# A change to a kernel

A Trainium2 kernel in raw Bass for eight cores. Each change is traced through the code before it is run; then its result is given, and at the end why.

## The inputs

From the reference program:

~~~python
D_MODEL = 2048
BATCH = 4
SEQ = 2048
DEPTH = 1
D_MIX = D_MODEL
HEAD_DIM = 64
D_ATTN = D_MIX // 2
N_Q_HEADS = D_ATTN // HEAD_DIM
N_KV_HEADS = 2
Q_PER_KV = N_Q_HEADS // N_KV_HEADS
D_KV = N_KV_HEADS * HEAD_DIM
WINDOW = 128
BLOCK = WINDOW
D_SGU = D_MIX - D_ATTN
SGU_GROUPS = 8
SGU_GROUP_DIM = D_SGU // SGU_GROUPS
CHUNK = 128
D_IN = D_ATTN + 2 * D_KV + D_ATTN + 3 * D_SGU
EPS = 1e-6
def setup_inputs(seed: int = 0) -> dict:
    key = jax.random.key(seed)
    ks = jax.random.split(key, 14)
    f32 = jnp.float32
    x = jax.random.normal(ks[0], (BATCH, SEQ, D_MODEL), f32)
    c = jax.random.normal(ks[1], (BATCH, D_MODEL), f32)
    norm_g = 1.0 + 0.05 * jax.random.normal(ks[2], (DEPTH, D_MODEL), f32)
    w_ada = 0.5 * D_MODEL ** -0.5 * jax.random.normal(ks[3], (DEPTH, D_MODEL, 3 * D_MODEL), f32)
    b_ada = 0.02 * jax.random.normal(ks[4], (DEPTH, 3 * D_MODEL), f32)
    w_in = D_MODEL ** -0.5 * jax.random.normal(ks[5], (DEPTH, D_MODEL, D_IN), f32)
    attn_sinks = 0.5 * jax.random.normal(ks[6], (DEPTH, N_Q_HEADS), f32)
    sgu_ln_g = 1.0 + 0.05 * jax.random.normal(ks[7], (DEPTH, D_SGU), f32)
    sgu_ln_b = 0.02 * jax.random.normal(ks[8], (DEPTH, D_SGU), f32)
    sgu_w = CHUNK ** -0.5 * jax.random.normal(ks[9], (DEPTH, SGU_GROUPS, CHUNK, CHUNK), f32)
    sgu_b = 1.0 + 0.1 * jax.random.normal(ks[10], (DEPTH, SGU_GROUPS, CHUNK), f32)
    w_out = D_MIX ** -0.5 * jax.random.normal(ks[11], (DEPTH, D_MIX, D_MODEL), f32)
    final_g = 1.0 + 0.05 * jax.random.normal(ks[12], (D_MODEL,), f32)
    return {"x": x, "c": c, "norm_g": norm_g, "w_ada": w_ada, "b_ada": b_ada,
            "w_in": w_in, "attn_sinks": attn_sinks, "sgu_ln_g": sgu_ln_g,
            "sgu_ln_b": sgu_ln_b, "sgu_w": sgu_w, "sgu_b": sgu_b, "w_out": w_out,
            "final_g": final_g}
~~~

## The kernel

This version passes the check below. Parts that the changes do not touch are left out, as marked.

~~~python
import numpy as np
import concourse.bass as bass
import concourse.mybir as mybir
from concourse.bass_utils import run_bass_kernel_spmd
F32 = mybir.dt.float32
BF16 = mybir.dt.bfloat16
U32 = mybir.dt.uint32
ALU = mybir.AluOpType
AF = mybir.ActivationFunctionType
AX = mybir.AxisListType
D = 2048
T = 1024
TH = T + 128
NB = 8
D_IN = 5376
EPS = 1e-6
NCORES = 8
NEG = -1e30
Q0, U0, K0, V0, V1, GA0, VS0, GS0, OUT0 = 0, 8, 16, 17, 18, 19, 27, 35, 43
NU = 32
SC0, SH0, CO0, GT0 = 0, 4, 8, 13
SHM, COM, GTM = 4, 5, 6
SHIFT_AT = {12: 4, 14: 5, 16: 6}
GATE_AT = {23: 0, 28: 1, 30: 2, 33: 3}
OUTS = [(b, h) for h in range(2) for b in range(3)] + [(b, h) for b in range(3, 8) for h in range(2)]
FIN = [max(j for j, o in enumerate(OUTS) if o[0] == b) for b in range(8)]
MIX_AT = {42: 0, 43: 1, 44: 2, 47: 3, 49: 4, 51: 5, 53: 6, 55: 7}
PARTS = [(j, g) for j in range(3) for g in (0, 2, 1, 3, 4, 5, 6, 7)] + [(3, g) for g in (2, 3, 0, 4, 5, 1, 6, 7)]
SUMS = [(j, g) for j, g in PARTS if g >= 2]
def alike(i):
    return sum((SUMS[k][0] == 0) == (SUMS[i][0] == 0) for k in range(i))
def unit(i):
    half, r = i // 16, i % 16
    return r // 4, 4 * half + r % 4
STEP_POS = [(int(20.5 + 0.7 * k), int((20.5 + 0.7 * k) % 1 * 16)) for k in range(10)]
STEP_POS += [(VS0 + k, 15) for k in range(8)]
STEP_POS += [(int(35.8 + 0.78 * k), int((35.8 + 0.78 * k) % 1 * 16)) for k in range(10)]
STEP_POS += [(OUT0 + k, 15) for k in range(7)]
def steps(g, ends):
    return [k for k, (sg, kc) in enumerate(STEP_POS) if sg == g and (kc == 15) == ends]
def pr(g):
    return g % 2
def done(g):
    return g + 1 if g < 2 else g - 5
def build_nc():
    nc = bass.Bass("TRN2", target_bir_lowering=False)
    def din(name, shape):
        return nc.dram_tensor(name, list(shape), F32, kind="ExternalInput").ap()
    x_d = din("x", [TH, D])
    c_d = din("c", [D])
    ng_d = din("norm_g", [D])
    wada_d = din("w_ada", [D, 3 * D])
    bada_d = din("b_ada", [3 * D])
    win_d = din("w_in", [D, D_IN])
    sink_d = din("sinks", [16])
    lng_d = din("ln_g", [1024])
    lnb_d = din("ln_b", [1024])
    sw_d = din("sgu_w", [8, 128, 128])
    sb_d = din("sgu_b", [1024])
    wout_d = din("w_out", [D, D])
    fg_d = din("final_g", [D])
    mask_d = din("masks", [128, 3 * 128])
    y_d = nc.dram_tensor("y", [T, D], F32, kind="ExternalOutput").ap()
    def shaped(ap, dims):
        if len(dims) == 1:
            return ap
        names = "abcd"[:len(dims)]
        sizes = dict(zip(names, dims))
        return ap.rearrange("p (%s) -> p %s" % (" ".join(names), " ".join(names)), **sizes)
    def own(name, dims, dtype, parts=128):
        n = int(np.prod(dims))
        return shaped(nc.alloc_sbuf_tensor("sb_" + name, [parts, n], dtype)[:, :], dims)
    def arena(name, nbytes):
        return nc.alloc_sbuf_tensor(name, [128, nbytes // 4], F32)
    def part(ar, off, dims, dtype):
        n = int(np.prod(dims)) * (2 if dtype == BF16 else 4)
        base = ar[:, off // 4:(off + n) // 4]
        if dtype == BF16:
            base = base.bitcast(BF16)
        return shaped(base, dims)
# ... lines 81 to 85 left out
    hT = part(hT_a, 0, [16, TH], BF16)
    fg_bc = part(hT_a, 0, [D], F32)
    xd = [part(hT_a, 8192 + 8192 * i, [D], F32) for i in range(3)]
    tmp = [part(hT_a, 32768 + 2048 * i, [512], F32) for i in range(2)]
    qT_a = arena("qT", 16384)
    qT = part(qT_a, 0, [8, T], BF16)
    Wnat = part(qT_a, 0, [8, 128], F32)
    Wtmp = part(qT_a, 4096, [8, 128], F32)
    vn_a = arena("vn", 16384)
    vn = part(vn_a, 0, [8, 1024], BF16)
    sq = part(vn_a, 0, [D], BF16)
    bl = part(vn_a, 4096, [1024], F32)
    br = part(vn_a, 8192, [1024], F32)
    ring_a = arena("ring", 65536)
    ring = [part(ring_a, s * 16384, [16, 512], BF16) for s in range(4)]
    gate_a = arena("gatea", 8192)
    gate_bc = part(gate_a, 0, [D], F32)
    ring += [part(aT_a, 0, [16, 512], BF16), part(vn_a, 0, [16, 512], BF16), part(gate_a, 0, [16, 256], BF16)]
    acc = [part(aT_a, 16384 + 4096 * i, [T], F32) for i in range(4)] + [part(gate_a, 4096 * i, [T], F32) for i in range(2)]
    kdup = own("kdup", [2, TH], BF16)
    V = own("V", [9, 128], BF16)
    R = own("R", [8, 128], F32)
    WT = own("WT", [8, 128], BF16)
    P = own("P", [3, 4, 132], BF16)
    PTc = own("PTc", [2, 4, 128], BF16)
    PTp = own("PTp", [2, 4, 128], BF16)
    mrow_a = arena("mrow", 4096)
    modrow = part(mrow_a, 0, [2, 512], F32)
    tnh_a = arena("tnha", 4096)
    tnh = part(tnh_a, 0, [1024], F32)
    mixb = [part(mrow_a, 0, [1024], F32), tnh]
    ident = own("ident", [128], BF16)
    identf = own("identf", [128], F32)
    selmat = own("selmat", [128], F32)
    sel = own("sel", [5], F32)
    onec = own("onec", [1], F32)
    mcur = own("mcur", [128], F32)
    mjc = own("mjc", [128], BF16)
    mjp = own("mjp", [128], BF16)
    neg0 = own("neg0", [256], BF16)
    cact_a = arena("cacta", 1152)
    cact = part(cact_a, 0, [16, 36], BF16)
    sqo = part(cact_a, 0, [512], BF16)
    shc = own("shc", [16, 36], BF16)
    qb = own("qb", [8], F32)
    ub = own("ub", [8], F32)
    kb = own("kb", [2], F32)
    c16 = part(hT_a, 0, [128], F32)[0:16]
    b48 = part(hT_a, 512, [128], F32)[0:48]
# ... lines 135 to 141 left out
    geff = own("geff", [16], F32)
    ssq = own("ssq", [16], F32)
    rtmp = own("rtmp", [16], F32)
    rstd = own("rstd", [16], F32)
    fss = own("fss", [8, 4], F32)
    fsum = own("fsum", [8], F32)
    frt = own("frt", [8], F32)
    frs = own("frs", [8], F32)
    mhalf = own("mhalf", [1], F32)
    lnst = own("lnst", [8, 16], F32)
    sinkb = own("sinkb", [16], F32)
    hp = own("hp", [1], F32)
    nmax = own("nmax", [3, 4], F32)
    den = own("den", [3, 4], F32)
    rden = own("rden", [3, 4], F32)
    pp = [nc.alloc_psum_tensor("pp%d" % i, [128, 1024], F32) for i in range(4)]
    def pair(i):
        return pp[i][:, :]
    def pair_bf(i):
        return pp[i][:, :].bitcast(BF16).rearrange("p (c t) -> p c t", t=128)
    def bank(i, a=0, b=512, p=(0, 128)):
        return pp[i // 2][p[0]:p[1], (i % 2) * 512 + a:(i % 2) * 512 + b]
    SC = pp[2][:, :].rearrange("p (h k) -> p h k", h=4)
    PT = bank(6).bitcast(BF16)[:, 0:512].rearrange("p (h q) -> p h q", h=4)
    PV = bank(7, 0, 256)
    def sl(i, n=128):
        return slice(i * n, i * n + n)
    def sem(name):
        return nc.alloc_semaphore(name)
    d_c, d_cst, d_w, d_hp, d_gb, d_fg = sem("d_c"), sem("d_cst"), sem("d_w"), sem("d_hp"), sem("d_gb"), sem("d_fg")
    d_x = [sem("d_x%d" % i) for i in range(3)]
    d_ring = [sem("d_ring%d" % i) for i in range(7)]
    d_xd = [sem("d_xd%d" % i) for i in range(3)]
    d_od = [sem("d_od%d" % i) for i in range(3)]
    pe_su, pe_xt, pe_ada, pe_mt, pe_g = sem("pe_setup"), sem("pe_xt"), sem("pe_ada"), sem("pe_modt"), sem("pe_group")
    pe_S, pe_T, pe_PV, pe_mix, pe_sel, pe_o = sem("pe_scores"), sem("pe_ptrans"), sem("pe_pv"), sem("pe_mix"), sem("pe_gatesel"), sem("pe_out")
    act_gr, act_h = sem("act_gaterow"), sem("act_h")
    act_su, act_sq, act_ev, act_mr, act_t = sem("act_setup"), sem("act_sq"), sem("act_hT"), sem("act_modrow"), sem("act_tanh")
    act_q, act_u, act_hs, act_k, act_e, act_fs = sem("act_q"), sem("act_u"), sem("act_shift"), sem("act_k"), sem("act_exp"), sem("act_fsq")
    dve_su, dve_xn, dve_ev, dve_mod, dve_h = sem("dve_setup"), sem("dve_xn"), sem("dve_hT"), sem("dve_mod"), sem("dve_h")
    dve_q, dve_k, dve_v, dve_ga, dve_gs, dve_u = sem("dve_q"), sem("dve_k"), sem("dve_v"), sem("dve_ga"), sem("dve_gs"), sem("dve_u")
    dve_hs, dve_cb, dve_us = sem("dve_shift"), sem("dve_corr"), sem("dve_ugate")
    pe_sp, act_sp, dve_sp = sem("pe_part"), sem("act_part"), sem("dve_part")
    dve_bs, dve_ag, dve_ln, pool_gt, dve_mx = sem("dve_bnstats"), sem("dve_bnaggr"), sem("dve_ln"), sem("pool_gate"), sem("dve_mixadd")
    dve_cp, dve_max, dve_rd, act_n, dve_pt, dve_at = sem("dve_sel"), sem("dve_max"), sem("dve_rden"), sem("act_norm"), sem("dve_pt"), sem("dve_attn")
    dve_m, dve_a, dve_fr, dve_o = sem("dve_outmul"), sem("dve_resid"), sem("dve_fsum"), sem("dve_y")
    pool_su, pool_rt, pool_rs, pool_e, pool_ln = sem("pool_setup"), sem("pool_rtmp"), sem("pool_rstd"), sem("pool_eps"), sem("pool_lnrstd")
    pool_mix, pool_ml, pool_a, pool_ft, pool_fr = sem("pool_mix"), sem("pool_mixlast"), sem("pool_resid"), sem("pool_ftmp"), sem("pool_frstd")
    def wcol(dram, c0, n=512):
        return dram[:, c0:c0 + n].rearrange("(k p) n -> p k n", p=128)
    XD = ((act_sq, 9), (dve_xn, 9))
    tiles = [("sc0", 1, ()), ("q0", 0, ()), ("sc1", 3, ()), ("q1", 2, ()),
             ("sc2", 1, ((pe_ada, 1),)), ("sc3", 5, ((act_sq, 9), (pe_su, 4))), ("u0", 4, XD),
             ("u1", 3, ((pe_ada, 2),)), ("sh0", 1, ((pe_ada, 3),)), ("sh1", 5, ((pe_ada, 4),)),
             ("kv", 6, ((dve_sp, 36),)), ("sh2", 1, ((pe_ada, 5),)), ("sh3", 5, ((pe_ada, 6),)),
             ("ga0", 1, ((pe_ada, 7),)), ("ga1", 5, ((pe_ada, 8),)), ("g0", 0, ((pe_ada, 9),)),
             ("vs0", 3, ((pe_ada, 12),)), ("vs1", 2, ((pe_ada, 10),)), ("g1", 1, ((pe_g, done(GA0 + 3)),)),
             ("g2", 0, ((pe_ada, 14),)), ("gs0", 1, ((pe_ada, 15),)), ("g3", 0, ((pe_ada, 16),)),
             ("gs1", 0, ((pe_ada, 17),)), ("w0", 3, ((pe_g, done(GS0 - 1)),)), ("w1", 2, ((pe_g, done(GS0 - 1)),)),
             ("w2", 1, ((pe_g, done(GS0 + 3)),)), ("w3", 0, ((pe_g, done(OUT0 - 1)),))]
    QUARTERED = ("q0", "q1", "ga0")
    d_quarter = {name: [sem("d_%s_%d" % (name, j)) for j in range(4)] for name in QUARTERED}
    tile_at = {}
    uses = [0] * 7
# ... lines 206 to 222 left out
    def emptied(e, g):
# ... lines 224 to 237 left out
        elif g < GS0:
            e.wait_ge(dve_ln, g - VS0 + 1)
        elif g < OUT0:
            e.wait_ge(dve_gs, g - GS0 + 1)
        else:
            e.wait_ge(dve_m, 2 * (g - OUT0) + 2)
    def shifted(e, c):
        if c % 3 == 2:
            e.wait_ge(act_hs, c // 3 + 1)
        else:
            e.wait_ge(dve_hs, c + 1 - (c + 1) // 3)
    with nc.Block() as block:
        @block.sync
        def _(e):
            for b in range(9):
                if b >= 3:
                    e.wait_ge(act_sq, b - 2)
                    e.wait_ge(dve_xn, b - 2)
                e.dma_start(out=xs[b % 3], in_=x_d[sl(b), :]).then_inc(d_x[b % 3], 16)
                if b == 2:
                    e.dma_start(out=br[1:2, :], in_=sb_d.unsqueeze(0)).then_inc(d_cst, 16)
                    e.wait_ge(dve_su, 1)
                    e.dma_start(out=bl[0:1, :], in_=lnb_d.unsqueeze(0)).then_inc(d_cst, 16)
                    e.dma_start(out=hp, in_=mask_d[127:128, 0:1].partition_broadcast(128)).then_inc(d_hp, 16)
                    e.dma_start(out=sinkb, in_=sink_d.partition_broadcast(128)).then_inc(d_hp, 16)
            e.wait_ge(pe_ada, CO0 + 5)
            e.dma_start(out=gate_bc, in_=bada_d[2 * D:3 * D].partition_broadcast(128)).then_inc(d_gb, 16)
            e.wait_ge(pe_g, done(OUT0 - 1))
            for b in range(NB):
                if b >= 3:
                    e.wait_ge(d_od[b % 3], 16 * (b // 3))
                if b == 2:
                    e.wait_ge(d_ring[0], tile_at["w3"][1])
                e.dma_start(out=xd[b % 3], in_=x_d[sl(b + 1), :]).then_inc(d_xd[b % 3], 16)
                if b == 2:
                    e.dma_start(out=fg_bc, in_=fg_d.partition_broadcast(128)).then_inc(d_fg, 16)
                if b >= 2:
                    e.wait_ge(dve_o, b - 1)
                    e.dma_start(out=y_d[sl(b - 2), :], in_=xd[(b - 2) % 3]).then_inc(d_od[(b - 2) % 3], 16)
            e.wait_ge(dve_o, 7)
            e.dma_start(out=y_d[sl(6), :], in_=xd[0]).then_inc(d_od[0], 16)
            for q in range(4):
                e.wait_ge(dve_o, 8 + q)
                e.dma_start(out=y_d[sl(7), sl(q, 512)], in_=xd[1][:, sl(q, 512)]).then_inc(d_od[1], 16)
            e.wait_ge(d_od[0], 16 * 3)
            e.wait_ge(d_od[1], 16 * 2 + 64)
            e.wait_ge(d_od[2], 16 * 2)
        @block.gpsimd
        def _(e):
            def load(name):
                slot, _, free = tile_at[name]
                for s, v in free:
                    e.wait_ge(s, v)
                e.dma_start(out=ring[slot], in_=src_of[name]).then_inc(d_ring[slot], 16)
            def load_quarter(name, j):
                slot, _, free = tile_at[name]
                for s, v in free:
                    e.wait_ge(s, v)
                e.dma_start(out=ring[slot][:, 4 * j:4 * j + 4],
                            in_=src_of[name][:, 4 * j:4 * j + 4]).then_inc(d_quarter[name][j], 16)
# ... lines 298 to 325 left out
            for b in range(9):
                e.wait_ge(act_sq, b + 1)
                e.tensor_scalar(out=rtmp[:, b:b + 1], in0=ssq[:, b:b + 1], scalar1=1.0 / D, scalar2=EPS,
                                op0=ALU.mult, op1=ALU.add).then_inc(pool_rt, 1)
                e.wait_ge(pool_rt, b + 1)
                e.tensor_tensor(out=rstd[:, b:b + 1], in0=rtmp[:, b:b + 1], in1=mhalf, op=ALU.pow).then_inc(pool_rs, 1)
# ... lines 332 to 335 left out
            def gate(t):
                e.wait_ge(act_gr, t + 1)
                e.wait_ge(d_gb, 16)
                o = gate_bc[:, sl(t, 512)]
                e.tensor_tensor(out=o, in0=o, in1=modrow[:, t % 2], op=ALU.add).then_inc(pool_gt, 1)
# ... lines 341 to 352 left out
            for b in range(NB):
                e.wait_ge(dve_ag, b + 1)
                e.tensor_scalar(out=lnst[:, b, 14:15], in0=lnst[:, b, 13:14], scalar1=1.0, scalar2=EPS,
                                op0=ALU.mult, op1=ALU.add).then_inc(pool_e, 1)
                e.wait_ge(pool_e, b + 1)
                e.tensor_tensor(out=lnst[:, b, 15:16], in0=lnst[:, b, 14:15], in1=mhalf, op=ALU.pow).then_inc(pool_ln, 1)
# ... lines 359 to 369 left out
            def mix(b):
                e.wait_ge(dve_mx, b + 1)
                m = mixb[b % 2].rearrange("p (a b) -> p a b", a=8)
                n = 7 if b == 0 else 8
                e.wait_ge(dve_us, n)
                e.tensor_tensor(out=aT[:, 8:8 + n, sl(b)], in0=m[:, 0:n], in1=aT[:, 8:8 + n, sl(b)],
                                op=ALU.mult).then_inc(pool_mix, 1)
                if b == 0:
                    e.wait_ge(dve_us, 8)
                    e.tensor_tensor(out=aT[:, 15, sl(b)], in0=m[:, 7], in1=aT[:, 15, sl(b)],
                                    op=ALU.mult).then_inc(pool_ml, 1)
            def norm(b):
                e.wait_ge(dve_fr, b + 1)
                e.tensor_scalar(out=frt[:, b:b + 1], in0=fsum[:, b:b + 1], scalar1=1.0 / D, scalar2=EPS,
                                op0=ALU.mult, op1=ALU.add).then_inc(pool_ft, 1)
                e.wait_ge(pool_ft, b + 1)
                e.tensor_tensor(out=frs[:, b:b + 1], in0=frt[:, b:b + 1], in1=mhalf, op=ALU.pow).then_inc(pool_fr, 1)
            mix(0)
            for j, (b, h) in enumerate(OUTS):
                if OUT0 + j in MIX_AT:
                    mix(MIX_AT[OUT0 + j])
                for f in range(NB):
                    if FIN[f] == j - 1:
# ... lines 393 to 402 left out
        def _(e):
            def copy(out, in_, scale=1.0):
                return e.activation(out=out, in_=in_, func=AF.Copy, scale=scale)
# ... lines 406 to 413 left out
            def square(b):
                e.wait_ge(d_x[b % 3], 16 * (b // 3 + 1))
                if b >= 1:
                    e.wait_ge(act_sq, b)
                e.activation(out=sq, in_=xs[b % 3], func=AF.Square, accum_out=ssq[:, b:b + 1]).then_inc(act_sq, 1)
            def mod_row(m, rows, src):
                e.wait_ge(pe_ada, rows)
                if m >= 2:
                    e.wait_ge(*((pe_mt, m - 1) if m < GTM + 2 else (pool_gt, m - GTM - 1)))
                copy(modrow[:, m % 2], src).then_inc(act_mr, 1)
            def scale(j):
                e.wait_ge(dve_mod, 2 * j + 2)
                if j == 0:
                    e.wait_ge(dve_ev, 9)
                    e.wait_ge(act_ev, 9)
                c = 4 * j + 3
                copy(hT[:, c], hT[:, c], geff[:, c:c + 1]).then_inc(act_h, 1)
            def add_shift(c):
                e.wait_ge(dve_mod, 9)
                e.wait_ge(pe_g, done(V1))
                e.activation(out=hT[:, c], in_=hT[:, c], func=AF.Identity, bias=modT[:, c:c + 1]).then_inc(act_hs, 1)
            def first_part(g):
                for h in range(2):
                    e.wait_ge(pe_sp, 2 * SUMS.index((0, g)) + h + 1)
                    copy(acc[g - 2][:, sl(h, 512)], bank(4 + h), 0.125).then_inc(act_sp, 1)
# ... lines 439 to 462 left out
                    copy(aT[:, g], pair(pr(g))).then_inc(act_u, 1)
                if g == K0:
                    e.wait_ge(pe_g, done(K0))
                    for half in range(2):
                        copy(kdup[64 * half:64 * half + 64, 0, 128:TH], pp[pr(K0)][0:64, :]).then_inc(act_k, 1)
                if g == V0:
                    e.wait_ge(pe_g, done(V0))
                    for half in range(2):
                        copy(kdup[64 * half:64 * half + 64, 0, 0:128], bank(2 * pr(V0), 0, 128, p=(0, 64))).then_inc(act_k, 1)
            mod_row(SHM, SH0 + 4, bank(6))
            for c in range(2, 16, 3):
                add_shift(c)
            mod_row(COM, CO0 + 5, bank(4))
            def exps(i):
                if 1 <= i <= NU:
                    e.wait_ge(dve_rd, i)
                    for k in range(4):
                        e.activation(out=P[:, (i - 1) % 3, k, 0:128], in_=P[:, (i - 1) % 3, k, 0:128], func=AF.Copy,
                                     scale=rden[:, (i - 1) % 3, k:k + 1]).then_inc(act_n, 1)
                if i >= NU:
                    return
                e.wait_ge(dve_max, i + 1)
                if i >= 3:
                    e.wait_ge(pe_T, i - 2)
                    e.wait_ge(dve_rd, i - 2)
                for k in range(4):
                    e.activation(out=P[:, i % 3, k, 0:129], in_=SC[:, k, 0:129], func=AF.Exp,
                                 bias=nmax[:, i % 3, k:k + 1], accum_out=den[:, i % 3, k:k + 1]).then_inc(act_e, 1)
            tan = 0
            for g in range(GA0, OUT0):
                for k in steps(g, False):
                    if g not in GATE_AT or STEP_POS[k][1] <= 9:
                        exps(k)
                if g in GATE_AT:
                    t = GATE_AT[g]
                    mod_row(GTM + t, GT0 + t + 1, bank(2 * (1 - pr(g))))
                    e.wait_ge(pe_sel, t + 1)
                    copy(modrow[:, t % 2], bank(2 * (1 - pr(g)) + 1), 0.5).then_inc(act_gr, 1)
                    for k in steps(g, False):
                        if STEP_POS[k][1] > 9:
                            exps(k)
                if g < VS0 or g >= GS0:
                    e.wait_ge(pe_g, done(g))
                    e.wait_ge(dve_ga, min(tan, 8))
                    if tan >= 9:
                        e.wait_ge(dve_us, tan - 8)
                    e.activation(out=tnh, in_=pair(pr(g)), func=AF.Tanh, scale=0.5).then_inc(act_t, 1)
                    tan += 1
                for k in steps(g, True):
                    exps(k)
            for j, (b, h) in enumerate(OUTS):
                for k in steps(OUT0 + j, True):
                    exps(k)
                for i in range(2):
# ... lines 517 to 526 left out
        def _(e):
            def tt(out, in0, in1, op):
                return e.tensor_tensor(out=out, in0=in0, in1=in1, op=op)
            def cp(out, in_):
                return e.tensor_copy(out=out, in_=in_)
            def ts(out, in0, s1, s2, op0, op1):
                return e.tensor_scalar(out=out, in0=in0, scalar1=s1, scalar2=s2, op0=op0, op1=op1)
            def stt(out, in0, s, in1, op0, op1):
                return e.scalar_tensor_tensor(out=out, in0=in0, scalar=s, in1=in1, op0=op0, op1=op1)
# ... lines 536 to 542 left out
            e.tensor_reduce(out=sel, in_=identf.rearrange("p (r j) -> p j r", r=4)[:, 0:5, :], axis=AX.X, op=ALU.add)
            cp(ident, identf).then_inc(dve_su, 1)
            e.wait_ge(act_su, 1)
            stt(cs, tT, 1.0, cT, ALU.add, ALU.mult).then_inc(dve_su, 1)
            e.wait_ge(dve_su, 4)
            cp(cact[:, :, 4], cs).then_inc(dve_su, 1)
            def normal(b):
                e.wait_ge(pool_rs, b + 1)
                if b >= 2:
                    e.wait_ge(pe_xt, b - 1)
                ts(xn[b % 2], xs[b % 3], rstd[:, b:b + 1], None, ALU.mult, ALU.bypass).then_inc(dve_xn, 1)
            normal(0)
            for b in range(9):
# ... lines 556 to 566 left out
            e.wait_ge(d_hp, 32)
            ts(neg0[:, 0:128], hp[:, 0:1].broadcast_to([128, 128]), -1.0, -NEG, ALU.add, ALU.mult).then_inc(dve_su, 1)
            def scale(j):
                c0 = 16 + 4 * j
                e.wait_ge(pe_mt, j + 1)
                stt(modT[:, c0:c0 + 4], bank(7, c0, c0 + 4), 0.5, badaT[:, c0:c0 + 4], ALU.mult, ALU.add).then_inc(dve_mod, 1)
                e.wait_ge(dve_mod, 2 * j + 1)
                stt(geff[:, 4 * j:4 * j + 4], modT[:, c0:c0 + 4], 1.0, ngT[:, 4 * j:4 * j + 4],
                    ALU.add, ALU.mult).then_inc(dve_mod, 1)
                e.wait_ge(dve_mod, 2 * j + 2)
                e.wait_ge(act_ev, 9)
                e.wait_ge(dve_ev, 9)
                for c in range(4 * j, 4 * j + 3):
                    ts(hT[:, c], hT[:, c], geff[:, c:c + 1], None, ALU.mult, ALU.bypass).then_inc(dve_h, 1)
            def add_part(j, g):
                last = SUMS.index((j - 1, g))
                for h in range(2):
                    e.wait_ge(pe_sp, 2 * SUMS.index((j, g)) + h + 1)
                    e.wait_ge(act_sp if j == 1 else dve_sp, 2 * alike(last) + h + 1)
                    a = acc[g - 2][:, sl(h, 512)]
                    stt(qT[:, g, sl(h, 512)] if j == 3 else a, bank(4 + h), 0.125, a, ALU.mult,
                        ALU.add).then_inc(dve_sp, 1)
            scale(0)
            for j in range(1, 4):
# ... lines 591 to 593 left out
                if j == 3:
                    e.wait_ge(pe_g, done(1))
                    ts(qT[:, 1], pair(1), 0.125, None, ALU.mult, ALU.bypass).then_inc(dve_q, 1)
            for g in range(U0, GA0):
                if g % 2 == 1 and g < K0:
# ... lines 599 to 604 left out
                if g == V0:
                    e.wait_ge(pe_g, done(V0))
                    for half in range(2):
                        cp(kdup[64 * half:64 * half + 64, 1, 0:128], bank(2 * pr(V0), 0, 128, p=(64, 128))).then_inc(dve_k, 1)
                    ts(V[:, 0:4].rearrange("p a b -> p (a b)"), bank(2 * pr(V0) + 1), 0.5, None, ALU.mult,
                       ALU.bypass).then_inc(dve_v, 1)
                    e.wait_ge(act_k, 4)
                    ts(V[:, 8], bank(2 * pr(V0), 128, 256), 0.5, None, ALU.mult, ALU.bypass).then_inc(dve_v, 1)
                if g == V1:
                    e.wait_ge(pe_g, done(V1))
                    ts(V[:, 4:8].rearrange("p a b -> p (a b)"), bank(2 * pr(V1)), 0.5, None, ALU.mult,
                       ALU.bypass).then_inc(dve_v, 1)
            e.wait_ge(pe_mt, SHM + 1)
            stt(modT[:, 0:16].rearrange("p (j m) -> p j m", j=4), bank(7, 0, 16).rearrange("p (m j) -> p j m", j=4), 0.5,
                badaT[:, 0:16].rearrange("p (j m) -> p j m", j=4), ALU.mult, ALU.add).then_inc(dve_mod, 1)
            e.wait_ge(dve_mod, 9)
            cp(shc[:, :, 4], modT[:, 0:16]).then_inc(dve_mod, 1)
# ... lines 622 to 626 left out
            terms = bank(7, 32, 52).rearrange("p (m j) -> p j m", j=5)
            ts(qb.rearrange("p (j m) -> p j m", j=2), terms[:, 1:3], 0.125, None, ALU.mult, ALU.bypass).then_inc(dve_cb, 1)
            cp(kb, bank(7, 56, 58)).then_inc(dve_cb, 1)
            cp(ub.rearrange("p (j m) -> p j m", j=2), terms[:, 3:5]).then_inc(dve_cb, 1)
            e.wait_ge(dve_cb, 2)
# ... lines 632 to 636 left out
            for g in range(2):
                ts(kdup[:, g], kdup[:, g], kb[:, g:g + 1], None, ALU.add, ALU.bypass).then_inc(dve_cb, 1)
            for c in range(8):
                ts(qT[:, c], qT[:, c], qb[:, c:c + 1], None, ALU.add, ALU.bypass).then_inc(dve_cb, 1)
            e.wait_ge(dve_v, 3)
            stt(V, bank(6, 0, 128).unsqueeze(1).broadcast_to([128, 9, 128]), 0.5, V, ALU.mult, ALU.add).then_inc(dve_cb, 1)
            mcur_b = mcur.bitcast(U32).unsqueeze(1).broadcast_to([128, 4, 128])
            mjc_b = mjc.unsqueeze(1).broadcast_to([128, 4, 128])
            mjp_b = mjp.unsqueeze(1).broadcast_to([128, 4, 128])
            def select_max(i):
                ghp, n = unit(i)
                e.wait_ge(pe_S, i + 1)
                e.copy_predicated(out=SC[:, :, 0:128], mask=mcur_b, data=SC[:, :, 128:256]).then_inc(dve_cp, 1)
                e.wait_ge(dve_cp, 2 * i + 1)
                s4 = 4 * ghp
                cp(SC[:, :, 128:129].rearrange("p (a b) o -> p a b o", a=2),
                   sinkb[:, s4:s4 + 4].rearrange("p (b a) -> p a b", a=2).unsqueeze(3)).then_inc(dve_cp, 1)
                e.wait_ge(dve_cp, 2 * i + 2)
                if i >= 3:
                    e.wait_ge(act_e, 4 * (i - 2))
                e.tensor_reduce(out=nmax[:, i % 3], in_=SC[:, :, 0:129], axis=AX.X, op=ALU.max,
                                negate=True).then_inc(dve_max, 1)
            def invert(i):
                e.wait_ge(act_e, 4 * i + 4)
                if i >= 3:
                    e.wait_ge(act_n, 4 * (i - 2))
                e.reciprocal(out=rden[:, i % 3], in_=den[:, i % 3]).then_inc(dve_rd, 1)
            def split(i):
                e.wait_ge(pe_T, i + 1)
                if i >= 2:
                    e.wait_ge(pe_PV, i - 1)
                tt(PTc[:, i % 2], PT, mjc_b, ALU.mult).then_inc(dve_pt, 1)
                tt(PTp[:, i % 2], PT, mjp_b, ALU.mult).then_inc(dve_pt, 1)
            def gated(i):
                ghp, n = unit(i)
                e.wait_ge(pe_PV, i + 1)
                e.wait_ge(dve_ga, 2 * ghp + 2)
                o = aT[:, 2 * ghp:2 * ghp + 2, sl(n)]
                tt(o, PV.rearrange("p (c q) -> p c q", c=2), o, ALU.mult).then_inc(dve_at, 1)
            def attend(s):
                if 0 <= s - 1 < NU:
                    invert(s - 1)
                if s < NU:
                    select_max(s)
                if 0 <= s - 3:
                    gated(s - 3)
                if 0 <= s - 2 < NU:
                    split(s - 2)
            def mix_add(g):
                b = MIX_AT[g]
                e.wait_ge(pe_mix, b + 1)
                if b == 1:
                    e.wait_ge(dve_us, 8)
                if b >= 2:
                    e.wait_ge(pool_mix, b - 1)
                    e.wait_ge(pool_ml, 1)
                p = 1 - pr(g)
                for c in range(8):
                    m = stt(mixb[b % 2][:, sl(c)], pp[p][:, sl(c)], lgT[:, c:c + 1], R[:, c], ALU.mult, ALU.add)
                m.then_inc(dve_mx, 1)
            tan = 0
            for g in range(GA0, OUT0):
                for k in steps(g, False):
                    if g not in MIX_AT or STEP_POS[k][1] <= 4:
                        attend(k)
                if g in MIX_AT:
                    mix_add(g)
                    for k in steps(g, False):
                        if STEP_POS[k][1] > 4:
                            attend(k)
                if g < VS0:
                    c = g - GA0
                    tan += 1
                    e.wait_ge(act_t, tan)
                    stt(aT[:, c], tnh, 1.0, pair(pr(g)), ALU.add, ALU.mult).then_inc(dve_ga, 1)
                elif g < GS0:
                    b = g - VS0
# ... lines 714 to 718 left out
                    e.wait_ge(pool_ln, b + 1)
                    ts(vn[:, b], pair(pr(g)), lnst[:, b, 12:13], lnst[:, b, 15:16], ALU.subtract, ALU.mult).then_inc(dve_ln, 1)
                else:
                    c = g - GS0
                    tan += 1
                    e.wait_ge(act_t, tan)
                    stt(tnh, tnh, 1.0, pair(pr(g)), ALU.add, ALU.mult).then_inc(dve_gs, 1)
                    e.wait_ge(dve_gs, c + 1)
                    stt(aT[:, 8 + c], aT[:, 8 + c], ub[:, c:c + 1], tnh, ALU.add, ALU.mult).then_inc(dve_us, 1)
                for k in steps(g, True):
                    attend(k)
            def out_scale(j, i):
                n, bt = 2 * j + i, 2 * OUTS[j][1] + i
                e.wait_ge(pe_o, n + 1)
                e.wait_ge(pool_gt, 4)
                if n >= 2:
                    e.wait_ge(pool_a, n - 1)
                tt(tmp[n % 2], bank(2 * pr(OUT0 + j) + i), gate_bc[:, sl(bt, 512)], ALU.mult).then_inc(dve_m, 1)
            def norm_sum(b):
                e.wait_ge(act_fs, 2 * FIN[b] + 2)
                e.tensor_reduce(out=fsum[:, b:b + 1], in_=fss[:, b], axis=AX.X, op=ALU.add).then_inc(dve_fr, 1)
            for j in range(16):
                for f in range(NB):
                    if FIN[f] == j - 1:
                        norm_sum(f)
                if OUT0 + j in MIX_AT:
                    mix_add(OUT0 + j)
                out_scale(j, 0)
                out_scale(j, 1)
                for k in steps(OUT0 + j, True):
                    attend(k)
                for f in range(NB):
                    if FIN[f] == j - 1:
                        e.wait_ge(pool_fr, f + 1)
                        e.wait_ge(d_fg, 16)
                        o = xd[f % 3]
                        stt(o, o, frs[:, f:f + 1], fg_bc, ALU.mult, ALU.mult).then_inc(dve_o, 1)
            e.wait_ge(dve_m, 32)
            tt(xd[1][:, sl(3, 512)], xd[1][:, sl(3, 512)], tmp[1], ALU.add).then_inc(dve_a, 1)
            norm_sum(7)
            e.wait_ge(pool_fr, 8)
            for q in range(4):
                o = xd[1][:, sl(q, 512)]
                stt(o, o, frs[:, 7:8], fg_bc[:, sl(q, 512)], ALU.mult, ALU.mult).then_inc(dve_o, 1)
        @block.tensor
        def _(e):
            def mm(out, lhs, rhs, start, stop):
                return e.matmul(out, lhsT=lhs, rhs=rhs, start=start, stop=stop)
            def tile(name):
                slot, count, _ = tile_at[name]
                if name not in QUARTERED:
                    e.wait_ge(d_ring[slot], count)
                return ring[slot]
            e.wait_ge(pool_su, 2)
            e.wait_ge(d_c, 64)
            col = 0
            for src, k in ((c16, 16), (b48, 48), (ng16, 16), (lg8, 8)):
                t = e.transpose(out=bank(7, col, col + k), in_=src, identity=identf[0:k, 0:k])
                col += k
            t.then_inc(pe_su, 1)
            e.wait_ge(dve_su, 3)
            def row(name, lhs, b, j=0, first=True, last=True):
                w = tile(name)
                for kc in range(16):
                    r = 32 * (kc % 4)
                    m = mm(bank(b, 0, 256 if name == "kv" else 512, p=(r, r + 32)), lhs[:, kc, 4 - j:36 - j], w[:, kc],
                           first and kc < 4, last and kc >= 12)
                m.then_inc(pe_ada, 1)
            def cols(m, col, n):
                e.wait_ge(act_mr, m + 1)
                for c in range(4):
                    i = mm(bank(7, col + n * c, col + n * c + n), modrow[:, m % 2, sl(c)], sel[:, 0:n], True, True)
                return i
            def scale_row(j):
                if j >= 1:
                    e.wait_ge(act_mr, j)
                row("sc%d" % j, cact, 6)
            def scale_cols(j):
                if j >= 1:
                    e.wait_ge(dve_mod, 2 * j - 1)
                cols(j, 16 + 4 * j, 1).then_inc(pe_mt, 1)
            for b in range(9):
# ... lines 801 to 804 left out
                for c in range(16):
                    t = e.transpose(out=pair_bf(b % 2)[:, c, :], in_=xn[b % 2][:, sl(c)], identity=ident)
                t.then_inc(pe_xt, 1)
                if b == 2:
                    e.wait_ge(d_w, 16)
                    for g in range(8):
                        t = e.transpose(out=pp[2][:, sl(g)], in_=Wnat[:, g], identity=identf)
                    t.then_inc(pe_su, 1)
                if b == 6:
                    e.wait_ge(pool_su, 16)
                    for h in range(2):
                        m = mm(bank(4 + h, 0, 512, p=(0, 1)), onec,
                               Wtmp[:, 4 * h:4 * h + 4].rearrange("p a b -> p (a b)"), True, True)
                    m.then_inc(pe_su, 1)
                if b == 7:
# ... lines 820 to 823 left out
            for g in range(8):
                m = mm(pp[2][:, sl(g)], bl[0:2, sl(g)], br[0:2, sl(g)], True, True)
            m.then_inc(pe_su, 1)
            def part_of(j, g):
# ... lines 828 to 848 left out
                    scale_row(1)
                    scale_cols(1)
                if i in (16, 24):
                    scale_row(i // 8)
                    scale_cols(i // 8)
                part_of(j, g)
            def scores(i):
                ghp, n = unit(i)
                g, c0 = ghp // 2, 2 * ghp
                if i == 0:
                    e.wait_ge(dve_cb, 14)
                    e.wait_ge(dve_su, 8)
                else:
                    e.wait_ge(act_e, 4 * i)
                if n == 0:
                    for b in range(2):
                        mm(SC[:, 2 * b:2 * b + 2], ident, neg0.unsqueeze(1).broadcast_to([128, 2, 256]), True, False)
                for c in range(2):
                    for r in range(2):
                        rows = slice(64 * r, 64 * r + 64)
                        m = mm(SC[:, 2 * r + c, :], qT[rows, c0 + c, sl(n)], kdup[rows, g, n * 128:n * 128 + 256],
                               n > 0, n > 0 or c == 1)
                m.then_inc(pe_S, 1)
            def turn(i):
                e.wait_ge(act_n, 4 * i + 4)
                if i >= 1:
                    e.wait_ge(dve_pt, 2 * i)
                for k in range(4):
                    t = e.transpose(out=PT[:, k, :], in_=P[:, i % 3, k, 0:128], identity=ident)
                t.then_inc(pe_T, 1)
            def values(i):
                ghp, n = unit(i)
                g = ghp // 2
                e.wait_ge(dve_pt, 2 * i + 2)
                if i >= 1:
                    e.wait_ge(dve_at, i)
                for kb, src in ((0, PTp), (1, PTc)):
                    for r in range(2):
                        m = mm(PV[64 * r:64 * r + 64, :], V[:, n + kb, 64 * g:64 * g + 64],
                               src[:, i % 2, 2 * r:2 * r + 2].rearrange("p a b -> p (a b)"), kb == 0, kb == 1)
                m.then_inc(pe_PV, 1)
            def attend(s):
                if 0 <= s - 3:
                    values(s - 3)
                if 0 <= s - 2 < NU:
                    turn(s - 2)
                if s < NU:
                    scores(s)
            def terms():
                e.wait_ge(dve_mod, 9)
                cols(COM, 32, 5)
                for g in range(2):
                    for half in range(2):
                        mm(bank(7, 56 + g, 57 + g, p=(64 * half, 64 * half + 64)),
                           modrow[:, COM % 2, 64 * g:64 * g + 64], sel[:, 0:1], True, True)
                mm(bank(6, 0, 128), selmat, modrow[:, COM % 2, 128:256], True, True).then_inc(pe_mt, 1)
            def beside(g, kc):
                if g == GA0 and kc == 4:
                    terms()
                if g in GATE_AT and kc == 9:
                    emptied(e, g - 1)
                    row("g%d" % GATE_AT[g], cact, 2 * (1 - pr(g)))
                for k in steps(g, kc == 15):
                    if kc == STEP_POS[k][1]:
                        attend(k)
                if g in GATE_AT and kc == 13:
                    t = GATE_AT[g]
                    e.wait_ge(act_mr, GTM + t + 1)
                    mm(bank(2 * (1 - pr(g)) + 1), selmat, modrow[:, t % 2], True, True).then_inc(pe_sel, 1)
                if g in MIX_AT and kc == (4 if g < OUT0 else 12):
                    b, p = MIX_AT[g], 1 - pr(g)
                    emptied(e, g - 1)
                    for c in range(8):
                        m = mm(pp[p][:, sl(c)], vn[:, b, sl(c)], WT[:, c], True, True)
                    m.then_inc(pe_mix, 1)
            def begin(g):
                emptied(e, g - 8 if g < U0 + 2 else g - 2)
                if g - 1 in GATE_AT:
                    e.wait_ge(act_gr, GATE_AT[g - 1] + 1)
                if g - 1 in MIX_AT:
                    e.wait_ge(dve_mx, MIX_AT[g - 1] + 1)
# ... lines 930 to 944 left out
            def shift_row(g):
                if g in SHIFT_AT:
                    j = SHIFT_AT[g] - SH0
                    if j == 0:
                        e.wait_ge(act_mr, SHM)
                    row("sh%d" % j, cact, 6, j, j == 0, False)
# ... lines 951 to 960 left out
            def vblock(b, out):
                for kc in range(16):
                    m = mm(out, hT[:, kc, sl(b)], w[:, kc, 128:256], kc == 0, kc == 15)
                return m
# ... lines 965 to 977 left out
            e.wait_ge(dve_sp, 36)
            row("q0", shc, 4, 1, True, False)
            row("q1", shc, 4, 2, False, False)
            row("u0", shc, 4, 3, False, False)
# ... lines 982 to 986 left out
            for g in range(VS0, GS0):
# ... lines 988 to 995 left out
                beside(g, 15)
            for g in range(GS0, OUT0):
                fm(g, "gs%d" % ((g - GS0) // 4), (g - GS0) % 4)
            for j, (b, h) in enumerate(OUTS):
                g = OUT0 + j
                begin(g)
                e.wait_ge(dve_at, 13 + b if b < 4 else 25 + b)
                if j == 0:
                    for k0, k1 in ((0, 8), (8, 15), (15, 16)):
# ... lines 1005 to 1008 left out
                        for t in range(2):
# ... lines 1010 to 1014 left out
                            if k1 == 16:
                                m.then_inc(pe_o, 1)
                else:
                    for t in range(2):
                        w = tile("w%d" % (2 * h + t))
                        for kc in range(16):
# ... lines 1021 to 1023 left out
                            if t == 0 and kc < 15:
                                beside(g, kc)
                        m.then_inc(pe_o, 1)
                beside(g, 15)
    return nc
_MASKS = None
def _masks(has_prev):
    j = np.arange(128)[:, None]
    i = np.arange(128)[None, :]
    mp = (j > i).astype(np.float32)
    mc = (j <= i).astype(np.float32)
    m0 = mp * (1.0 if has_prev else 0.0)
    return np.ascontiguousarray(np.stack([m0, mp, mc], axis=1).reshape(128, 3 * 128))
def kernel(x, c, norm_g, w_ada, b_ada, w_in, attn_sinks, sgu_ln_g, sgu_ln_b, sgu_w, sgu_b, w_out, final_g):
    x = np.asarray(x, np.float32)
    B, S, _ = x.shape
# ... lines 1040 to 1073 left out
~~~

## The check

Each version is built for the chip and then run in the instruction-level simulator with its race detector on. The run must end, and the outputs must be finite and agree with the reference within bounds. A version can fail by a data race, a semaphore race, a deadlock, NaN or inf, wrong values, a read of memory that it has not written, or a refusal by the build. The simulator fills memory that was never written with NaN and refuses most reads of bytes that still belong to an earlier tile.

## Change 1, to the kernel above

~~~diff
--- before.py
+++ after.py
@@ -35,7 +35,7 @@
 STEP_POS = [(int(20.5 + 0.7 * k), int((20.5 + 0.7 * k) % 1 * 16)) for k in range(10)]
 STEP_POS += [(VS0 + k, 15) for k in range(8)]
 STEP_POS += [(int(35.8 + 0.78 * k), int((35.8 + 0.78 * k) % 1 * 16)) for k in range(10)]
-STEP_POS += [(OUT0 + k, 15) for k in range(7)]
+STEP_POS += [(OUT0 + k, 15) for k in range(8)]
 def steps(g, ends):
     return [k for k, (sg, kc) in enumerate(STEP_POS) if sg == g and (kc == 15) == ends]
 def pr(g):
@@ -106,9 +106,9 @@
     V = own("V", [9, 128], BF16)
     R = own("R", [8, 128], F32)
     WT = own("WT", [8, 128], BF16)
-    P = own("P", [3, 4, 132], BF16)
-    PTc = own("PTc", [2, 4, 128], BF16)
-    PTp = own("PTp", [2, 4, 128], BF16)
+    P = own("P", [3, 4, 144], BF16)
+    PTc = own("PTc", [3, 4, 128], BF16)
+    PTp = own("PTp", [4, 128], BF16)
     mrow_a = arena("mrow", 4096)
     modrow = part(mrow_a, 0, [2, 512], F32)
     tnh_a = arena("tnha", 4096)
@@ -162,19 +162,19 @@
     def bank(i, a=0, b=512, p=(0, 128)):
         return pp[i // 2][p[0]:p[1], (i % 2) * 512 + a:(i % 2) * 512 + b]
     SC = pp[2][:, :].rearrange("p (h k) -> p h k", h=4)
-    PT = bank(6).bitcast(BF16)[:, 0:512].rearrange("p (h q) -> p h q", h=4)
     PV = bank(7, 0, 256)
     def sl(i, n=128):
         return slice(i * n, i * n + n)
     def sem(name):
         return nc.alloc_semaphore(name)
+    d_pt = [sem("d_pt%d" % i) for i in range(3)]
     d_c, d_cst, d_w, d_hp, d_gb, d_fg = sem("d_c"), sem("d_cst"), sem("d_w"), sem("d_hp"), sem("d_gb"), sem("d_fg")
     d_x = [sem("d_x%d" % i) for i in range(3)]
     d_ring = [sem("d_ring%d" % i) for i in range(7)]
     d_xd = [sem("d_xd%d" % i) for i in range(3)]
     d_od = [sem("d_od%d" % i) for i in range(3)]
     pe_su, pe_xt, pe_ada, pe_mt, pe_g = sem("pe_setup"), sem("pe_xt"), sem("pe_ada"), sem("pe_modt"), sem("pe_group")
-    pe_S, pe_T, pe_PV, pe_mix, pe_sel, pe_o = sem("pe_scores"), sem("pe_ptrans"), sem("pe_pv"), sem("pe_mix"), sem("pe_gatesel"), sem("pe_out")
+    pe_S, pe_PV, pe_mix, pe_sel, pe_o = sem("pe_scores"), sem("pe_pv"), sem("pe_mix"), sem("pe_gatesel"), sem("pe_out")
     act_gr, act_h = sem("act_gaterow"), sem("act_h")
     act_su, act_sq, act_ev, act_mr, act_t = sem("act_setup"), sem("act_sq"), sem("act_hT"), sem("act_modrow"), sem("act_tanh")
     act_q, act_u, act_hs, act_k, act_e, act_fs = sem("act_q"), sem("act_u"), sem("act_shift"), sem("act_k"), sem("act_exp"), sem("act_fsq")
@@ -262,8 +262,19 @@
                     e.dma_start(out=sinkb, in_=sink_d.partition_broadcast(128)).then_inc(d_hp, 16)
             e.wait_ge(pe_ada, CO0 + 5)
             e.dma_start(out=gate_bc, in_=bada_d[2 * D:3 * D].partition_broadcast(128)).then_inc(d_gb, 16)
+            def turn(i):
+                e.wait_ge(act_n, 4 * i + 4)
+                if i >= 3:
+                    e.wait_ge(pe_PV, i - 2)
+                for k in range(4):
+                    e.dma_start(out=PTc[:, i % 3, k], in_=P[:, i % 3, k, 0:128], transpose=True).then_inc(d_pt[i % 3], 16)
+            for i in range(27):
+                turn(i)
             e.wait_ge(pe_g, done(OUT0 - 1))
             for b in range(NB):
+                if b == 3:
+                    for i in range(27, NU):
+                        turn(i)
                 if b >= 3:
                     e.wait_ge(d_od[b % 3], 16 * (b // 3))
                 if b == 2:
@@ -483,7 +494,7 @@
                     return
                 e.wait_ge(dve_max, i + 1)
                 if i >= 3:
-                    e.wait_ge(pe_T, i - 2)
+                    e.wait_ge(d_pt[i % 3], 64 * (i // 3))
                     e.wait_ge(dve_rd, i - 2)
                 for k in range(4):
                     e.activation(out=P[:, i % 3, k, 0:129], in_=SC[:, k, 0:129], func=AF.Exp,
@@ -662,11 +673,12 @@
                     e.wait_ge(act_n, 4 * (i - 2))
                 e.reciprocal(out=rden[:, i % 3], in_=den[:, i % 3]).then_inc(dve_rd, 1)
             def split(i):
-                e.wait_ge(pe_T, i + 1)
-                if i >= 2:
-                    e.wait_ge(pe_PV, i - 1)
-                tt(PTc[:, i % 2], PT, mjc_b, ALU.mult).then_inc(dve_pt, 1)
-                tt(PTp[:, i % 2], PT, mjp_b, ALU.mult).then_inc(dve_pt, 1)
+                e.wait_ge(d_pt[i % 3], 64 * (i // 3 + 1))
+                if i >= 1:
+                    e.wait_ge(pe_PV, i)
+                tt(PTp, PTc[:, i % 3], mjp_b, ALU.mult).then_inc(dve_pt, 1)
+                e.wait_ge(dve_pt, 2 * i + 1)
+                tt(PTc[:, i % 3], PTc[:, i % 3], mjc_b, ALU.mult).then_inc(dve_pt, 1)
             def gated(i):
                 ghp, n = unit(i)
                 e.wait_ge(pe_PV, i + 1)
@@ -678,10 +690,10 @@
                     invert(s - 1)
                 if s < NU:
                     select_max(s)
-                if 0 <= s - 3:
-                    gated(s - 3)
-                if 0 <= s - 2 < NU:
-                    split(s - 2)
+                if 0 <= s - 4:
+                    gated(s - 4)
+                if 0 <= s - 3 < NU:
+                    split(s - 3)
             def mix_add(g):
                 b = MIX_AT[g]
                 e.wait_ge(pe_mix, b + 1)
@@ -869,29 +881,20 @@
                         m = mm(SC[:, 2 * r + c, :], qT[rows, c0 + c, sl(n)], kdup[rows, g, n * 128:n * 128 + 256],
                                n > 0, n > 0 or c == 1)
                 m.then_inc(pe_S, 1)
-            def turn(i):
-                e.wait_ge(act_n, 4 * i + 4)
-                if i >= 1:
-                    e.wait_ge(dve_pt, 2 * i)
-                for k in range(4):
-                    t = e.transpose(out=PT[:, k, :], in_=P[:, i % 3, k, 0:128], identity=ident)
-                t.then_inc(pe_T, 1)
             def values(i):
                 ghp, n = unit(i)
                 g = ghp // 2
                 e.wait_ge(dve_pt, 2 * i + 2)
                 if i >= 1:
                     e.wait_ge(dve_at, i)
-                for kb, src in ((0, PTp), (1, PTc)):
+                for kb, src in ((0, PTp), (1, PTc[:, i % 3])):
                     for r in range(2):
                         m = mm(PV[64 * r:64 * r + 64, :], V[:, n + kb, 64 * g:64 * g + 64],
-                               src[:, i % 2, 2 * r:2 * r + 2].rearrange("p a b -> p (a b)"), kb == 0, kb == 1)
+                               src[:, 2 * r:2 * r + 2].rearrange("p a b -> p (a b)"), kb == 0, kb == 1)
                 m.then_inc(pe_PV, 1)
             def attend(s):
-                if 0 <= s - 3:
-                    values(s - 3)
-                if 0 <= s - 2 < NU:
-                    turn(s - 2)
+                if 0 <= s - 4:
+                    values(s - 4)
                 if s < NU:
                     scores(s)
             def terms():
~~~

### Trace

1. Hunks in order.
 - `STEP_POS`: the tail goes from 7 to 8 entries, so 36 steps.
 - `P` rows widen to 144, `PTc` becomes `[3, 4, 128]`, `PTp` becomes `[4, 128]`.
 - The PSUM view `PT` (bank 6) goes; semaphores `d_pt[0..2]` arrive; `pe_T` goes.
 - SP gains `turn(i)`: four transposing DMAs from `P[i%3]` into `PTc[i%3]`. Units 0 to 26 come before the wait on `pe_g`, units 27 to 31 at `b == 3`.
 - ACT `exps`: the wait on `pe_T` becomes one on `d_pt[i % 3]`.
 - DVE `split` waits on `d_pt`, writes `PTp` and then masks `PTc` in place. `attend` now uses lags 4 and 3.
 - PE `turn` is removed, `values` reads the new layouts, and the lag is 4.

2. Step count. The lists hold 10 + 8 + 10 + 8 = 36 entries, steps 0 to 35. At s = 35, `gated(31)` and `values(31)` run, so all 32 units drain. `exps(32)` normalises unit 31, and `exps(33..35)` do nothing. None of the fractional entries reaches kc 15: the largest are 14, at 21.9 and 38.92. Hence steps 28 to 35 sit exactly at the ends of groups `OUT0 + 0` to `OUT0 + 7`.

3. Layout for the DMA. A P row of 144 bf16 is 288 bytes, 9 × 32. A `PTc` row is 256 bytes. The dtype is 2-byte, there are 128 partitions, and the issuer is SP. The Trainium skill's DMA page asks for an HWDGE queue, an SBUF destination, a 2-byte dtype, a partition count that is a multiple of 16 and 32-byte alignment. The strides meet this; the base addresses depend partly on allocations left out (lines 81 to 85), but the tensors from `kdup` to `WT` are 4608, 2304, 4096 and 2048 bytes, all multiples of 32. SBUF growth: P goes from 3168 to 3456 bytes, `PTc` from 2048 to 3072, and `PTp` from 2048 to 1024, so 288 bytes net. All the new transposes are on one queue, so no second transposing stream appears in the printed lines.

4. Can `d_pt` be met by the wrong increments? Unit i uses `d_pt[i % 3]`, four DMAs of 16, so 64 per unit. For unit 0, `split(0)` waits for 64. Unit 3 on the same semaphore is issued after `e.wait_ge(pe_PV, i - 2)`, which for i = 3 is 1: `values(0)` has ended, and that followed `split(0)`. So the wait for 64 can only be met by unit 0's four DMAs. For a middle unit, i = 13: `split` waits for 64 × 5 = 320 on `d_pt[1]`, fed by units 1, 4, 7, 10 and 13. Units do not overlap on one semaphore; the full count closes this.

5. Is P overwritten under the DMA? `exps(i)` waits for `64 * (i // 3)`: for i = 3, 64, meaning unit 0's transposes have landed. The transposes start after `act_n` reaches 4i + 4, the fourth normalised row of unit i. Closed on both sides.

6. `PTc` and `PTp` reuse. The DMA into slot i % 3 waits until `values(i - 3)` has ended. `split(i)` waits for `pe_PV` ≥ i before rewriting the single `PTp`. The first multiply gives `dve_pt` = 2i + 1, which is awaited before the in-place mask of `PTc`, since the first multiply reads it. `values` waits for 2i + 2. The operands `src[:, 2 * r:2 * r + 2]` fit both `PTp` and `PTc[:, i % 3]`, giving 256 columns into PV.

7. Waits removed with PE `turn`: `act_n` and `dve_pt` guarded the transposes into bank 6, which no longer exist. `scores(i)` keeps `act_e` at 4i for SC, and `values` keeps `dve_at` for PV in bank 7. Nothing printed relied on the removed pair for another buffer.

8. Does the two-part placement of SP's turns let the queue progress? SP issues in program order, so a blocked wait holds everything after it. Units 0 to 26 first: `turn(26)` needs `act_n` 108, given by `exps(27)` in group 42, and `pe_PV` 24, given by `values(23)` at step 27, also in group 42. Both precede the end of the main groups, so this part can finish. Then SP waits for `pe_g` at `done(OUT0 - 1)`, which is reachable.

9. Now the output loop on SP. At b = 0 and 1 it loads `xd[0]` and `xd[1]`. At b = 2 it waits for `d_ring[0]` (tile w3), loads `xd[2]` and `fg_bc`, and then, since `b >= 2`, executes `e.wait_ge(dve_o, b - 1)`, which is `dve_o` ≥ 1. Only after that does b become 3, where `for i in range(27, NU): turn(i)` stands. So `turn(27)` is behind the first increment of `dve_o`.

10. When does DVE first increment `dve_o`? `OUTS` begins (0,0), (1,0), (2,0), (0,1), so `FIN[0]` = 3. In the loop over j the final `stt(...)` with `.then_inc(dve_o, 1)` runs when `FIN[f] == j - 1`, hence first at j = 4. In the same loop body, `for k in steps(OUT0 + j, True): attend(k)` stands before it, and DVE is also in order.

11. What do those attends need? j = 0 runs `attend(28)`: `split(25)`, whose DMAs are among the first 27. j = 1 runs `attend(29)`: `split(26)`, also there. j = 2 runs `attend(30)`: `split(27)`, with `e.wait_ge(d_pt[i % 3], 64 * (i // 3 + 1))`, so `d_pt[0]` ≥ 640. The units on `d_pt[0]` issued so far are 0, 3, ..., 24: nine of them, 576. Only `turn(27)` can add the last 64.

12. Is there another way out? `turn` is issued on SP alone, and `dve_o` appears only in the DVE loop at j ≥ 4 and in its tail. SP at b = 2 waits for DVE at j = 4; DVE at j = 2 waits for SP at b = 3. The cycle has no timing in it. PE then stops too, at `values(27)` in step 31. The ring wait on w3 at b = 2 does not change this: whether or not it is met, `turn(27)` comes later. The lines left out of the DVE and SP streams do not fall between these points.

13. Weighing. The buffers, counts and reuse guards of the new transposes close in steps 3 to 7. The base alignment and the transposing DMA form remain a small build risk. The cycle in steps 9 to 12 is certain on every schedule: `split(27)` needs a DMA queued behind a wait for block 0's result, which DVE produces only after `split(27)`. The run is expected to stop in the output groups with `d_pt[0]` at 576 and `dve_o` at 0.

Verdict before the run: it deadlocks (chance of passing: 3 in 100).

### Result

The version deadlocked.

~~~text
DeadlockException: Deadlock detected!
simulate(): machine quiescent with 5 timeline(s) still parked — deadlock:
  Core 0: SP waits for DVE, DVE waits for SP.
  Core 0: SP is stuck at I-239 (EventSemaphore, just before kernel.py:287): dve_y (Sem179) is 0 and must be >= 1. DVE I-2304 (TensorScalarPtr, kernel.py:546) would add 1, but comes 65 instructions after I-2239, where DVE is stuck; 10 more instructions would add to it.
  Core 0: DVE is stuck at I-2239 (EventSemaphore, just before kernel.py:540): d_pt0 (Sem100) is 576 and must be >= 640. SP I-243 (DmaTransposeAnt, kernel.py:270) would add 16, but comes 4 instructions after I-239, where SP is stuck; 7 more instructions would add to it.
  Core 0: ACT is stuck at I-1188 (EventSemaphore, just before kernel.py:500): d_pt0 (Sem100) is 576 and must be >= 640. SP I-243 (DmaTransposeAnt, kernel.py:270) would add 16, but comes 4 instructions after I-239, where SP is stuck; 7 more instructions would add to it.
  Core 0: PL is stuck at I-499 (EventSemaphore, just before kernel.py:410): dve_outmul (Sem176) is 6 and must be >= 7. DVE I-2247 (TensorTensor, kernel.py:540) would add 1, but comes 8 instructions after I-2239, where DVE is stuck; 25 more instructions would add to it.
  Core 0: PE is stuck at I-5440 (EventSemaphore, just before kernel.py:778): dve_pt (Sem174) is 54 and must be >= 56. DVE I-2241 (TensorTensor, kernel.py:540) would add 1, but comes 2 instructions after I-2239, where DVE is stuck; 9 more instructions would add to it.
~~~

## Trying a fix

Steps 9 to 12 found it: SP waits for dve_y (0, needs 1) ahead of `turn(27)`, while DVE and ACT wait for d_pt0 at 640, stuck at 576. The last five turns must precede SP's `dve_o` wait but follow the `xd[2]` and `fg_bc` loads.

~~~diff
--- before.py
+++ after.py
@@ -273,7 +273,4 @@
             e.wait_ge(pe_g, done(OUT0 - 1))
             for b in range(NB):
-                if b == 3:
-                    for i in range(27, NU):
-                        turn(i)
                 if b >= 3:
                     e.wait_ge(d_od[b % 3], 16 * (b // 3))
@@ -283,4 +280,6 @@
                 if b == 2:
                     e.dma_start(out=fg_bc, in_=fg_d.partition_broadcast(128)).then_inc(d_fg, 16)
+                    for i in range(27, NU):
+                        turn(i)
                 if b >= 2:
                     e.wait_ge(dve_o, b - 1)
~~~

`turn(31)` needs `act_n` 128 and `pe_PV` 29, both from step 32 at j = 4. That step needs only blocks 0 to 2 in `xd`, already loaded, and no `dve_o`. Block 3 is reloaded after `dve_o` 1, before its own use at j = 6 blocks anything. Semaphore totals and space stay the same. What remains is a race or wrong value among the late units, or a left-out wait, hidden by the deadlock. Chance of passing: 85 in 100.

The patched version passed the check.

The pass confirms that the cycle is gone; the patched version was not run on a chip. The patch cures the fault. "must precede SP's `dve_o` wait but follow the `xd[2]` and `fg_bc` loads" is too strong in both halves. Only turns 27 to 29 must precede the wait for `dve_o` 1: `attend(32)`, which stands before that increment, runs `split(29)`, while `split(30)` comes at j = 5. Only turns 30 and 31 need the `xd[2]` load before them. They need steps 31 and 32, and DVE reaches step 31 after `out_scale(3, 0)`, whose wait on `pool_a` covers an add into block 2; that add is in Pool lines left out, so this half is inferred. No turn needs the `fg_bc` load first, since `d_fg` is first awaited after `attend(32)`. The patch thus puts block 0's store behind `turn(30)` and `turn(31)`, an order that the cure does not need.

## Why change 1 failed

The rule comes from the code and the message: an in-order queue must issue a producer before a wait that depends on it. Before the change PE issued `turn`, and SP's output loop carried no input of the attention steps, so its wait on `dve_o` held nothing that DVE needed first. A chip would hang too (not run): the Trainium skill's page on debugging hangs names unsatisfiable semaphore waits as a cause.

The trace in hindsight. Steps 9 to 12 decided it, and the message confirms them.

Step 3 rested partly on omitted lines for base alignment; step 13's build doubt is settled for the checker, since the failing version was built and ran its transposes for 27 units. The patched version keeps the new buffers and guards of steps 3 to 7 and passes, so the check reports no fault there. The trace left out ACT's stall in `exps(30)`, on the same count as DVE's; it is a consequence, not another cause.

To carry over. When work moves onto an in-order queue that also holds waits, list for each moved item which waits stand before it, and check that the engine releasing each wait does not need the item first, directly or through another engine.
